# A change to a kernel

A Trainium2 kernel in raw Bass. Each change is traced through the code before it is run; then its result is given, and at the end why.

## The inputs

From the reference program:

~~~python
D_MODEL = 1024
BATCH = 1
SEQ = 256
DEPTH = 2
CHUNK = 64
N_MIXERS = 2
D_FF = 2816
PLE_DIM = 256
S5_GROUP = 16
S5_GROUPS = D_MODEL // S5_GROUP
S5_STATE = 64
SB_HEAD_DIM = 64
SB_HEADS = D_MODEL // SB_HEAD_DIM
Q_BLOCK = 128
N_A = (DEPTH + 1) // 2
N_B = DEPTH // 2
EPS = 1e-6
DT_MIN = 1e-3
DT_MAX = 1e-1
kernel_name = 'hybrid_s5_stickbreaking_macaron'
_drawn_inputs = setup_inputs
def setup_inputs(seed: int = 0) -> dict:
    key = jax.random.key(seed)
    ks = jax.random.split(key, 32)
    f32 = jnp.float32
    nrm = lambda k, shape, s: jax.random.normal(k, shape, f32) * s
    gain = lambda k, shape: 1.0 + 0.02 * jax.random.normal(k, shape, f32)
    d_in = D_MODEL ** -0.5
    a_im0 = math.pi * jnp.arange(S5_STATE, dtype=f32)
    return {
        'x': jax.random.normal(ks[0], (BATCH, SEQ, D_MODEL), f32),
        'p': jax.random.normal(ks[1], (DEPTH, BATCH, SEQ, PLE_DIM), f32),
        'ffn1_norm': gain(ks[2], (DEPTH, D_MODEL)),
        'ffn1_w1': nrm(ks[3], (DEPTH, D_MODEL, D_FF), d_in),
        'ffn1_w3': nrm(ks[4], (DEPTH, D_MODEL, D_FF), d_in),
        'ffn1_w2': nrm(ks[5], (DEPTH, D_FF, D_MODEL), D_FF ** -0.5),
        'mix_norm': gain(ks[6], (DEPTH, D_MODEL)),
        'ffn2_norm': gain(ks[7], (DEPTH, D_MODEL)),
        'ffn2_w1': nrm(ks[8], (DEPTH, D_MODEL, D_FF), d_in),
        'ffn2_w3': nrm(ks[9], (DEPTH, D_MODEL, D_FF), d_in),
        'ffn2_w2': nrm(ks[10], (DEPTH, D_FF, D_MODEL), D_FF ** -0.5),
        'ple_norm': gain(ks[11], (DEPTH, D_MODEL)),
        'ple_proj': nrm(ks[12], (DEPTH, PLE_DIM, D_MODEL), PLE_DIM ** -0.5),
        'ple_gate': nrm(ks[13], (DEPTH, D_MODEL, D_MODEL), d_in),
        's5_w_in': nrm(ks[14], (N_A, D_MODEL, D_MODEL), d_in),
        's5_a_re': -0.5 + 0.01 * jax.random.normal(ks[15], (N_A, S5_GROUPS, S5_STATE), f32),
        's5_a_im': a_im0 + 0.01 * jax.random.normal(ks[16], (N_A, S5_GROUPS, S5_STATE), f32),
        's5_log_dt': jax.random.uniform(ks[17], (N_A, S5_GROUPS), f32,
                                        math.log(DT_MIN), math.log(DT_MAX)),
        's5_b_re': nrm(ks[18], (N_A, S5_GROUPS, S5_STATE, S5_GROUP), (2 * S5_GROUP) ** -0.5),
        's5_b_im': nrm(ks[19], (N_A, S5_GROUPS, S5_STATE, S5_GROUP), (2 * S5_GROUP) ** -0.5),
        's5_c_re': nrm(ks[20], (N_A, S5_GROUPS, S5_GROUP, S5_STATE), S5_STATE ** -0.5),
        's5_c_im': nrm(ks[21], (N_A, S5_GROUPS, S5_GROUP, S5_STATE), S5_STATE ** -0.5),
        's5_d': jax.random.normal(ks[22], (N_A, D_MODEL), f32),
        's5_w_glu': nrm(ks[23], (N_A, D_MODEL, 2 * D_MODEL), d_in),
        'sb_w_qkv': nrm(ks[24], (N_B, D_MODEL, 3 * D_MODEL), d_in),
        'sb_w_o': nrm(ks[25], (N_B, D_MODEL, D_MODEL), d_in),
        'final_norm': gain(ks[26], (D_MODEL,)),
    }
def setup_inputs(seed=0):
    import zlib
    import numpy as np
    out = dict(_drawn_inputs(seed))
    spreads = {}
    factors = {'ffn1_norm': 5.244,
     'mix_norm': 12.838,
     'ffn2_norm': 6.251,
     'ple_norm': 64.0,
     's5_a_re': 64.0,
     's5_b_re': 3.119,
     's5_b_im': 3.188,
     's5_c_re': 3.149,
     's5_c_im': 3.158,
     'final_norm': 7.837}
    for name, (base, spread) in spreads.items():
        noise = np.random.default_rng([zlib.crc32(name.encode()), seed]).standard_normal(out[name].shape)
        drawn = base * np.exp(spread * noise) if base else spread * noise
        out[name] = __import__('jax').numpy.asarray(drawn.astype(out[name].dtype))
    for name, factor in factors.items():
        out[name] = (out[name] * factor).astype(out[name].dtype)
    return out
~~~

## The kernel

This version passes the check below. Parts that the changes do not touch are left out, as marked.

~~~python
from contextlib import ExitStack
import concourse.bass as bass
from concourse import mybir
F32 = mybir.dt.float32
F32R = mybir.dt.float32r
BF16 = mybir.dt.bfloat16
ALU = mybir.AluOpType
ACT = mybir.ActivationFunctionType
P = 128
EPS = 1e-6
HALF = [0, 0, 1, 0, 1, 0, 1, 0, 1, 0]
TURN = 6.28125, 0.0019354820251464844, -1.7484556e-07
# ... lines 13 to 15 left out
        self.kind, self.layer = kind, layer
# ... lines 17 to 28 left out
    for index, (kind, layer) in enumerate(kinds):
# ... lines 30 to 35 left out
def hybrid_trunk(nc, x, p, ffn1_norm, ffn1_w1, ffn1_w3, ffn1_w2, mix_norm, ffn2_norm, ffn2_w1, ffn2_w3, ffn2_w2,
                 ple_norm, ple_proj, ple_gate, s5_w_in, s5_a_re, s5_a_im, s5_log_dt, s5_b_re, s5_b_im,
                 s5_c_re, s5_c_im, s5_d, s5_w_glu, sb_w_qkv, sb_w_o, final_norm, out, kinds=KINDS):
    _, T, D = x.shape
    DFF = ffn1_w1.shape[2]
    KD = D // P
    TB = T // P
    NG = DFF // 256
    NB = KD // 2
    RING = 3
# ... lines 46 to 49 left out
    H, S = s5_b_re.shape[3], s5_b_re.shape[2]
    NQ = D // (2 * H)
    TAU, NC = 4, T // 4
    QG = 8
# ... lines 54 to 58 left out
    with ExitStack() as ctx:
# ... lines 60 to 70 left out
        def sem(name):
            return ctx.enter_context(nc.semaphore(name))
# ... lines 73 to 78 left out
        squares = sb("squares", [P, 2, 2, T])
        square_sum = sb("square_sum", [P, 2, T])
# ... lines 81 to 88 left out
        b_n = sb("b_n", [P, 2, T])
        silu = sb("silu", [P, 2, T])
        prod = sb("prod", [P, 2, T])
# ... lines 92 to 103 left out
        ident = sb("ident", [P, P])
# ... lines 105 to 111 left out
        z_ops = sb("z_ops", [P, 2, NB, 4, T], F32R, at=spot["w_in_state"])
        turn_cos = sb("turn_cos", [P, NQ, NC])
        turn_sin = sb("turn_sin", [P, NQ, NC])
# ... lines 115 to 123 left out
        scratch = sb("scratch", [P, 2, 512], at=spot["p_hi"])
# ... lines 125 to 133 left out
        drop_both = sb("drop_both", [P, DEPTH, 2, HW], F32R, at=mixer + 12 * KD * T + 20 * DEPTH * HW)
# ... lines 135 to 137 left out
        bank = [ctx.enter_context(nc.psum_tensor(f"bank{b}", [P, 2, T], F32)) for b in range(2)]
        stat = ctx.enter_context(nc.psum_tensor("stat", [P, 512], F32))
        misc = ctx.enter_context(nc.psum_tensor("misc", [P, 512], F32))
# ... lines 141 to 159 left out
        state_zeroed, state_first = sem("state_zeroed"), sem("state_first")
        turns_ready = sem("turns_ready")
        block_done, block_skip = sem("block_done"), sem("block_skip")
        block_first, block_taken = sem("block_first"), sem("block_taken")
        turned_done, turned_taken = sem("turned_done"), sem("turned_taken")
        u_scaled, u_placed = sem("u_scaled"), sem("u_placed")
# ... lines 166 to 172 stand in the diff
        z_done, abs_done, exp_done, log_done = sem("z_done"), sem("abs_done"), sem("exp_done"), sem("log_done")
        drop_done, drop_masked = sem("drop_done"), sem("drop_masked")
        drop_hi_done, drop_lo_done = sem("drop_hi_done"), sem("drop_lo_done")
        exponent_done, att_done, o_done = sem("exponent_done"), sem("att_done"), sem("o_done")
        gain_turned = sem("gain_turned")
# ... lines 178 to 180 left out
        op_hi_done, op_lo_done = sem("op_hi_done"), sem("op_lo_done")
# ... lines 182 to 198 left out
        def gain_col(st, k):
            i = (8 if st.kind == "final" else 2 * norm_of[st.kind] + st.layer) * KD + k
# ... lines 201 to 204 left out
            return buf[:, n % RING, :].rearrange("p (k c) -> p k c", k=4)
        GATE, OUT = 0, 1
        GLU = [(w, j, half) for half in range(2) for j in range(NB) for w in (GATE, OUT) if (w, j) != (OUT, NB - 1)] + \
              [(OUT, NB - 1, half) for half in range(2)]
        glu_bank = [[bank[0], bank[1], acc[2], stat], [acc[0], acc[1], acc[3], misc]]
# ... lines 210 to 228 stand in the diff
        y_bank = [stat, acc[0].rearrange("p a t -> p (a t)"), stat, misc]
        def c_half(b, i, e):
            t = acc[b].rearrange("p a t -> p (a t)").rearrange("p (q e h) -> p q e h", e=2, h=H)
            return c_in[S * e:S * e + S, i, 16 * b:16 * b + 16, :], t[S * i:S * i + S, :, e, :]
        z_set = [o.u + 1 for o in stages if o.kind == "s5"]
        def peeled(nxt):
            return 3 if nxt.kind == "s5" else 1
        def block_at(c):
            i = c - (CHUNKS["ffn1"] - 4 - NQ // 2 + 1)
            return (i // 2, i % 2) if 0 <= i < NQ // 2 else (None, None)
        def operand(u, k):
            if u in z_set:
                return [z_ops[:, i, k // 2, k % 2, :] for i in range(2)]
# ... lines 242 to 252 left out
        def _(sp):
            def load(n, slot, src, shape_k):
                if not isinstance(n, int) or n >= RING:
                    sp.wait_ge(lo_done, n - (RING - 1))
                dst = raw[:, slot, :]
                if shape_k:
                    dst = raw[:, slot, 0:src.shape[1] * src.shape[2]].rearrange("p (k c) -> p k c", k=src.shape[1])
                sp.dma_start(dst, src).then_inc(raw_landed[slot], 16)
            def load_s5_parameters():
# ... lines 262 to 264 left out
                sp.dma_start(s5_rows[:, 3, 0:2 * H], s5_d[0].rearrange("(q c) -> q c", q=NQ)).then_inc(s5_landed, 16)
                for i, c in enumerate((s5_c_re, s5_c_im)):
                    sp.dma_start(c_rows[:, :, i], c[0].rearrange("(k g) h p -> (g h) k p", k=KD)).then_inc(c_landed, 16)
# ... lines 268 to 352 left out
        def _(pool):
# ... lines 354 to 400 left out
            def link(ins):
                links[0] += 1
                ins.then_inc(pool_step, 1)
                pool.wait_ge(pool_step, links[0])
# ... lines 405 to 414 left out
            def s5_parameters():
                lam_re, lam_im, dt, skip_col, decay_log, angle, mag, cos, sin, fr, fi, t0, t1, t2 = range(14)
                A, F, E = 14, 22, 30
# ... lines 418 to 457 left out
                for tau in range(TAU):
# ... lines 459 to 461 left out
                    both(w_in_state, 0, tau, ALU.subtract)
                    tt(xy[0], p_re, b_in[:, 1])
                    tt(xy[1], p_im, b_in[:, 0])
                    both(w_in_state, 1, tau, ALU.add)
                pool.wait_ge(state_zeroed, 4)
                for j in range(1, TAU + 1):
                    if j == TAU:
# ... lines 469 to 472 left out
                    both(w_state_out, 0, j, ALU.add)
                    tt(xy[0], c_in[:, 1], p_re)
                    tt(xy[1], c_in[:, 0], p_im)
                    both(w_state_out, 1, j, ALU.subtract)
# ... lines 477 to 480 left out
                e_re, e_im = sm(E), sm(E + 1)
                product(e_re, e_im, sm(cos), sm(sin), sm(cos), sm(sin), sm(t0), sm(t1))
                product(sm(fr), sm(fi), e_re, e_im, e_re, e_im, sm(t0), sm(t1))
                link(pool.memset(turn_cos[:, :, 0:1], 1.0))
                link(pool.memset(turn_sin[:, :, 0:1], 0.0))
                n, cur, new = 1, (sm(fr), sm(fi)), (e_re, e_im)
                while n < NC:
                    xn = [tmp[:, i, 0:NQ * n].rearrange("p (q c) -> p q c", c=n) for i in range(2)]
                    product(turn_cos[:, :, n:2 * n], turn_sin[:, :, n:2 * n], turn_cos[:, :, 0:n], turn_sin[:, :, 0:n],
                            over(cur[0], n), over(cur[1], n), *xn)
                    product(*new, *cur, *cur, sm(t0), sm(t1))
# ... lines 492 to 517 stand in the diff
        def _(act):
            for i, src in enumerate(norms):
                act.dma_start(gain_rows[2 * i * KD:2 * (i + 1) * KD, :], src.rearrange("l (k p) -> (l k) p", p=P))\
                    .then_inc(gains_landed, 16)
            act.dma_start(gain_rows[8 * KD:9 * KD, :], final_norm.rearrange("(k p) -> k p", p=P))\
                .then_inc(gains_landed, 16)
            def split_hi(n, slot, uses, width=1024):
# ... lines 525 to 527 left out
                act.activation(w_hi[:, slot, 0:width], raw[:, slot, 0:width], ACT.Copy).then_inc(hi_done, 1)
# ... lines 529 to 531 left out
            def prep(v, u, banks=range(NB)):
                for b in banks:
                    act.wait_ge(x_new, 4 * v + b + 1)
                    if u is not None:
                        for k in (2 * b, 2 * b + 1):
                            act.activation(op_hi[:, HALF[u], k, :], xT[:, k, :], ACT.Copy,
                                           scale=gain_col(stages[v], k)).then_inc(op_hi_done, 1)
                    if b >= 2 or v > 0:
                        act.wait_ge(squares_used, 4 * v + 2 * (b >= 2))
                    act.activation(squares[:, b % 2], xT[:, 2 * b:2 * b + 2, :], ACT.Square).then_inc(squared, 1)
            def ffn(st, nxt):
# ... lines 543 to 548 left out
                def do_g_hi(g, half):
                    act.wait_ge(prod_done, base + g + 1)
                    act.activation(g_hi[:, half], prod[:, :, :], ACT.Copy).then_inc(g_hi_done, 1)
# ... lines 552 to 597 left out
            def ffn_in_two(st, nxt):
                n0, base = st.n0, NG * st.f
                def copy_low(h, n):
                    act.wait_ge(pe_done, n)
                    act.activation(low_part[:, h], pairs[h][:, :, 1, :], ACT.Copy).then_inc(low_copied, 1)
                for g in range(NG):
# ... lines 604 to 619 left out
                    act.activation(g_all[:, 2 * g:2 * g + 2, 0, :], prod[:, :, :], ACT.Copy).then_inc(g_hi_done, 1)
# ... lines 621 to 649 left out
            def s5_in():
                act.wait_ge(s5_landed, 16 * 4)
                act.activation(s5_rows[:, 2, :].rearrange("q (e p) -> q e p", e=2),
                               dt_rows[:, :].unsqueeze(2).broadcast_to([NQ, 2, S]), ACT.Copy).then_inc(rows_spread, 1)
            def s5_take():
                act.wait_ge(s5_turned, 1)
                act.activation(small[:, 2, :], misc[:, P + NQ * 2:P + NQ * 3], ACT.Exp).then_inc(small_ready, 1)
# ... lines 657 to 660 left out
            def c_take():
                act.wait_ge(c_turned, 2)
                for i in range(2):
                    for e in range(2):
                        dst, src = c_half(1, i, e)
                        ins = act.activation(dst, src, ACT.Copy, scale=1.0 - 2 * i)
                ins.then_inc(c_ready, 1)
            def zero_state(i):
                half = w_state_out[:, 1, 16 * i:16 * i + 16].rearrange("p q t e h -> p (q t e h)")
                act.activation(half.rearrange("p (n c) -> p n c", c=P), zeros_b[:, :].unsqueeze(1).broadcast_to([P, 20, P]),
                               ACT.Copy).then_inc(state_zeroed, 1)
            def first_state():
                act.wait_ge(state_zeroed, 4)
                act.wait_ge(c_ready, 2)
                for e in range(2):
                    r = slice(64 * e, 64 * e + 64)
                    for part in range(2):
                        act.activation(w_state_out[r, part, :, 0, e, :], c_in[r, part], ACT.Copy).then_inc(state_first, 1)
# ... lines 679 to 686 left out
            def s5_blocks(c):
# ... lines 688 to 692 left out
                for quad in (2, 3):
                    r = slice(32 * quad, 32 * quad + 32)
                    act.activation(o[r, :, 32 * quad:P], o[0:32, :, 0:P - 32 * quad], ACT.Copy).then_inc(block_taken, 1)
                act.wait_ge(turned_done, 2 * i + 1)
                act.activation(w_in_state[:, 0, 4 * i:4 * i + 4].rearrange("p q t e h -> p (q t e h)"), stat[:, :],
                               ACT.Copy).then_inc(turned_taken, 1)
            def s5(st, nxt):
                n0, zu = st.n0, st.u + 1
                scaled_u = scratch[:, 1, :].rearrange("p (k c t) -> p k c t", k=2, t=TAU)
                def place(j):
                    act.wait_ge(u_scaled, j + 1)
                    for quad in (2, 3):
                        for tau in range(TAU):
                            src = scaled_u[32 * quad:32 * quad + 32, :, :, tau]
# ... lines 707 to 731 stand in the diff
                            act.wait_ge(pe_done, n0 + i + 1)
                            if st.e or j:
                                act.wait_ge(gated, st.e + j)
                            gate = glu_bank[GATE][j]
                            if j == NB - 1:
                                gate = gate.rearrange("p (k t) -> p k t", k=2)
# ... lines 738 to 740 left out
            def attention(st, nxt):
                n0, o_set = st.n0, st.u + 1
                split(n0 + 3)
                for half in range(2):
# ... lines 745 to 748 left out
                    for tb in range(TB):
                        act.activation(val[:, tb, 512 * half:512 * half + 512], val_bank[half][tb], ACT.Copy,
# ... lines 751 to 755 left out
                for s in range(STEPS):
# ... lines 757 to 768 left out
                    if 0 <= h < NH:
# ... lines 770 to 772 left out
                        act.activation(drop_both[:, h % DEPTH, 0], drop[:, h % DEPTH], ACT.Copy).then_inc(drop_hi_done, 1)
# ... lines 774 to 780 left out
                    if 0 <= h and h % 2:
                        act.wait_ge(o_done, h + 1)
                        act.activation(op_hi[:, HALF[o_set], h // 2, :], acc[2 + h // 2 % 2][:, 0, :], ACT.Copy)\
                            .then_inc(op_hi_done, 1)
# ... lines 785 to 798 left out
            act.activation(gain[:, :], misc[:, 0:9 * KD], ACT.Copy).then_inc(gain_ready, 1)
# ... lines 800 to 822 left out
        def _(dve):
            def split_lo(n, slot, width=1024):
                dve.wait_ge(hi_done, n + 1)
                dve.tensor_tensor(w_lo[:, slot, 0:width], raw[:, slot, 0:width], w_hi[:, slot, 0:width].bitcast(F32),
                                  ALU.subtract).then_inc(lo_done, 1)
# ... lines 828 to 830 left out
            def op_low(v, u, b):
                if u is None:
                    return
                for k in (2 * b, 2 * b + 1):
                    dve.wait_ge(op_hi_done, KD * u + k + 1)
# ... lines 836 to 862 left out
            def c_take():
                dve.wait_ge(c_turned, 1)
                for i in range(2):
                    for e in range(2):
                        dst, src = c_half(0, i, e)
# ... lines 868 to 870 left out
            def link(ins, wait=True):
                links[0] += 1
                ins.then_inc(dve_step, 1)
                if wait:
                    dve.wait_ge(dve_step, links[0])
# ... lines 876 to 957 left out
            def ffn_in_two(st, nxt):
# ... lines 959 to 981 left out
                def residual(j):
# ... lines 983 to 991 left out
                    dve.tensor_tensor(xj, xj, b_n[:, :, :], ALU.add).then_inc(x_new, 1)
# ... lines 993 to 1023 left out
            def p_low(q):
                dve.wait_ge(p_hi_done, q + 1)
                dve.tensor_tensor(p_lo[:, :, :], misc[:, :].rearrange("p (k t) -> p k t", k=2), p_hi[:, :, :].bitcast(F32),
                                  ALU.subtract).then_inc(p_lo_done, 1)
            def ple(st, nxt):
# ... lines 1029 to 1037 left out
                for j in range(NB):
# ... lines 1039 to 1041 left out
                    dve.tensor_tensor(a_n[:, :, :], ple_bank[j][:, :, :], r_bc, ALU.mult).then_inc(gate_taken, 1)
# ... lines 1043 to 1045 left out
                    dve.tensor_tensor(b_n[:, :, :], proj_bank[j][:, :, :], silu[:, :, :], ALU.mult).then_inc(gated, 1)
# ... lines 1047 to 1049 left out
                    dve.tensor_tensor(xj, xj, b_n[:, :, :], ALU.add).then_inc(x_new, 1)
# ... lines 1051 to 1060 left out
            def s5_blocks(c):
# ... lines 1062 to 1072 left out
                dve.tensor_tensor(kk[0:32, :, 0:32], kk[0:32, :, 0:32], skip[:, 4 * i:4 * i + 4, :], ALU.add)\
# ... lines 1074 to 1077 left out
            def s5(st, nxt):
                n0, zu, v, u = st.n0, st.u + 1, nxt.v, nxt.u
                scaled_u = scratch[:, 1, :].rearrange("p (k c t) -> p k c t", k=2, t=TAU)
                def place(j):
# ... lines 1082 to 1084 left out
                    dve.tensor_tensor(scratch[:, 1, :].rearrange("p (k t) -> p k t", k=2), bank[j % 2][:, :, :], r_bc, ALU.mult)\
                        .then_inc(u_scaled, 1)
                    dve.wait_ge(u_scaled, j + 1)
                    for quad in (0, 1):
                        for tau in range(TAU):
                            src = scaled_u[32 * quad:32 * quad + 32, :, :, tau]
                            dst = u_steps[32 * tau:32 * tau + 32, 8 * j:8 * j + 8, :]
# ... lines 1092 to 1103 stand in the diff
                    stat_mean(st.v)
                    stat_diag(st.v)
                def row():
                    stat_row(st.v)
                    dve.wait_ge(r_row_ready, st.v + 1)
                def turn_back(g):
                    cos, sin, _ = tables(g)
# ... lines 1111 to 1113 left out
                    if g:
                        dve.wait_ge(state_im, g)
                        dve.wait_ge(state_re, g)
                    link(dve.tensor_tensor(A, x_re, cos, ALU.mult), wait=False)
                    link(dve.tensor_tensor(B, x_im, sin, ALU.mult), wait=False)
                    link(dve.tensor_tensor(C, x_im, cos, ALU.mult), wait=False)
                    link(dve.tensor_tensor(E, x_re, sin, ALU.mult))
                    link(dve.tensor_tensor(A, A, B, ALU.add), wait=False)
                    dve.tensor_tensor(C, C, E, ALU.subtract).then_inc(x_back, 1)
                def scan(g):
                    cos, sin, fall = tables(g)
                    dve.wait_ge(dve_step, links[0])
                    dve.tensor_tensor_scan(B, fall, A, 0.0, ALU.mult, ALU.add).then_inc(scanned, 1)
                    dve.wait_ge(x_back, g + 1)
                    dve.tensor_tensor_scan(E, fall, C, 0.0, ALU.mult, ALU.add).then_inc(scanned, 1)
                    dve.wait_ge(scanned, 2 * g + 2)
                    link(dve.tensor_tensor(A, B, cos, ALU.mult), wait=False)
                    link(dve.tensor_tensor(C, E, sin, ALU.mult))
# ... lines 1132 to 1137 stand in the diff
                        op_low(v, u, GLU[i - 9][1])
                    for kind, *g in DVE_WORK.get(i, []):
                        {"mean": mean, "row": row, "place": place, "back": turn_back, "scan": scan, "low": z_low}[kind](*g)
                    if i >= 8:
                        which, j, half = GLU[i - 8]
                        if half and which == OUT:
# ... lines 1144 to 1148 left out
                            dve.tensor_tensor(b_n[:, :, :], y[:, :, :], silu[:, :, :], ALU.mult).then_inc(gated, 1)
# ... lines 1150 to 1152 left out
                            dve.tensor_tensor(xj, xj, b_n[:, :, :], ALU.add).then_inc(x_new, 1)
                split(n0 + 26)
                op_low(v, u, NB - 1)
            def attention(st, nxt):
                n0, o_set = st.n0, st.u + 1
                def take_kq(j, which):
                    dve.wait_ge(pe_done, n0 + 10 + 4 * j + 2 * which)
                    dst = (kT, qT)[which][:, 2 * j:2 * j + 2, :]
                    if which:
                        op = dve.scalar_tensor_tensor(out=dst, in0=bank[1][:, :, :], scalar=SCALE, in1=r_bc,
                                                      op0=ALU.mult, op1=ALU.mult)
                    else:
                        op = dve.tensor_tensor(dst, bank[0][:, :, :], r_bc, ALU.mult)
                    op.then_inc(bank_taken, 2)
                def take_out(j):
                    xj = xT[:, 2 * j:2 * j + 2, :]
                    dve.wait_ge(x_new, 4 * nxt.v)
                    dve.tensor_tensor(xj, xj, out_bank[j][:, :, :], ALU.add).then_inc(x_new, 1)
# ... lines 1171 to 1184 left out
                for s in range(STEPS):
# ... lines 1186 to 1196 left out
                    if 0 <= h < NH:
                        dve.wait_ge(drop_hi_done, h + 1)
                        dve.tensor_tensor(drop_both[:, h % DEPTH, 1], drop[:, h % DEPTH],
                                          drop_both[:, h % DEPTH, 0].bitcast(F32), ALU.subtract).then_inc(drop_lo_done, 1)
                    h = s - 3
                    if 0 <= h and h % 2:
                        dve.wait_ge(op_hi_done, KD * o_set + h // 2 + 1)
                        dve.tensor_tensor(op_lo[:, HALF[o_set], h // 2, :], acc[2 + h // 2 % 2][:, 0, :],
                                          op_hi[:, HALF[o_set], h // 2, :].bitcast(F32), ALU.subtract)\
                                              .then_inc(op_lo_done, 1)
# ... lines 1207 to 1253 left out
        def _(pe):
# ... lines 1255 to 1258 left out
            def stat_sum(v):
                pe.wait_ge(sum_ready, v + 1)
                for tb in range(TB):
                    mm = pe.matmul(stat[:, tb:tb + 1], square_sum[:, 0, tb * P:(tb + 1) * P], ones[:, 0:1],
                                   start=True, stop=True)
                mm.then_inc(sum_col, 1)
            def last_sum(v):
                pe.wait_ge(sum_ready, v + 1)
                for i, tile in enumerate((square_sum[:, 0], squares[:, 1, 0], squares[:, 1, 1])):
                    if i == 1:
                        pe.wait_ge(squared, 4 * v + 4)
                    for tb in range(TB):
                        mm = pe.matmul(stat[:, tb:tb + 1], tile[:, tb * P:(tb + 1) * P], ones[:, 0:1],
                                       start=i == 0 and tb == 0, stop=i == 2, skip_group_check=True)
                mm.then_inc(sum_col, 1)
            def stat_spread(v):
                for tb in range(TB):
                    pe.wait_ge(diag_ready, TB * v + tb + 1)
                    mm = pe.matmul(stat[:, 256 + tb * P:256 + (tb + 1) * P], ones[:, :], r_diag[:, tb, :],
                                   start=True, stop=True)
                mm.then_inc(r_spread, 1)
            def chunk_a(n, slot, half, o, u, ready=True, hooks={}, kks=range(4)):
                pe.wait_ge(lo_done, n + 1)
                for kk in kks:
                    k = 4 * half + kk
                    if not ready:
                        pe.wait_ge(op_lo_done, KD * u + k + 1)
                    for m in range(2):
                        wh, wl = (w[:, slot, (kk * 2 + m) * P:(kk * 2 + m + 1) * P] for w in (w_hi, w_lo))
                        mm = products(o[:, m, :], wh, wl, *operand(u, k), k == 0 and m == 0, k == KD - 1)
                    if kk == 3:
                        mm.then_inc(pe_done, 1)
                    if k in hooks:
                        hooks[k]()
            def open_acc():
                for b in range(NB):
                    pe.matmul(acc[b][:, 0, 0:2], zeros_b[:, :], zeros_b[:, 0:2], start=True, stop=True,
                              skip_group_check=True)
# ... lines 1297 to 1299 left out
            def ple(st):
                n0, u = st.n0, st.u
                pe.wait_ge(p_lo_done, st.q + 1)
                for early in (True, False):
                    for kt in range(2):
# ... lines 1305 to 1308 left out
                        for m in range(KD - 2) if early else (KD - 2, KD - 1):
                            wh, wl = (w[:, (n0 + kt) % RING, m * P:(m + 1) * P] for w in (w_hi, w_lo))
                            mm = products(proj_bank[m // 2][:, m % 2, :], wh, wl, p_hi[:, kt, :], p_lo[:, kt, :],
                                          kt == 0 and m % 2 == 0, kt == 1)
                        if not early:
                            mm.then_inc(pe_done, 1)
# ... lines 1315 to 1319 left out
            def s5_turn():
# ... lines 1321 to 1327 left out
                for k in range(KD):
                    mm = pe.transpose(acc[k // 4].rearrange("p a t -> p (a t)")[:, P * (k % 4):P * (k % 4) + P],
                                      c_rows[:, k].rearrange("p i s -> p (i s)"), ident[:, :])
                    if k % 4 == 3:
                        mm.then_inc(c_turned, 1)
            def s5_blocks(c):
# ... lines 1334 to 1340 left out
                if not second:
                    pe.wait_ge(block_taken, 4 * i)
                    pe.wait_ge(turned_taken, 2 * i)
                    for q in range(4):
                        for part in range(2):
                            lhs = w_in_state[:, part, 4 * i + q, TAU - 1, :, :].rearrange("p e h -> p (e h)")
                            rhs = w_state_out[:, part, 4 * i + q, 0:TAU].rearrange("p t e h -> p (t e h)")
                            mm = pe.matmul(misc[0:32, P * q:P * q + P], lhs, rhs, start=part == 0, stop=part == 1)
                    mm.then_inc(block_done, 1)
                pe.wait_ge(turned_taken, 2 * i + second)
                for q in range(4):
                    mm = pe.transpose(stat[:, P * q:P * q + P], w_in_state[:, second, 4 * i + q].rearrange("p t e h -> p (t e h)"),
                                      ident[:, :])
                mm.then_inc(turned_done, 1)
            def s5(st):
# ... lines 1356 to 1358 left out
                def state_in(g, part):
# ... lines 1360 to 1363 left out
                    o = x_bank(g)[part]
                    for q in range(QG):
                        w = w_in_state[:, part, QG * g + q].rearrange("p t e h -> p (t e h)")
                        mm = pe.matmul(o[:, NC * q:NC * q + NC], w, u_steps[:, QG * g + q, :], start=True, stop=True)
                    if part:
                        mm.then_inc(s_in_done, 1)
# ... lines 1370 to 1376 stand in the diff
                        qq = QG * g + q
                        pe.matmul(y_bank[g][:, NC * q:NC * q + NC], within[qq // 16][:, qq % 16, :], u_steps[:, qq, :],
                                  start=q == 0, stop=False, skip_group_check=True)
                def state_out(g, part):
                    pe.wait_ge((state_re, state_im)[part], g + 1)
                    states = squares[:, part].rearrange("p a t -> p (a t)")
                    for q in range(QG):
                        w = w_state_out[:, part, QG * g + q, 1:TAU + 1].rearrange("p t e h -> p (t e h)")
                        mm = pe.matmul(y_bank[g][:, NC * q + 1:NC * q + NC], w, states[:, NC * q:NC * q + NC - 1], start=False,
# ... lines 1386 to 1392 stand in the diff
                def at(i):
                    h = 4 * (i % 2) if i < 8 else 4 * GLU[i - 8][2]
                    hooks = {h + k: lambda k=k: between(i, k) for k in range(4)}
                    if i == 1:
                        hooks = {h + 3: lambda: stat_sum(st.v)}
                    if i == 2:
                        hooks = {h + 1: lambda: stat_spread(st.v)}
                    return hooks
                for i in range(24):
# ... lines 1402 to 1407 left out
                    else:
# ... lines 1409 to 1413 left out
                        pe.wait_ge(op_lo_done, KD * (u + 1) + 4 * (half + 1))
# ... lines 1415 to 1418 left out
            def head_step(s):
                h = s
                if h < NH:
# ... lines 1422 to 1426 left out
                    pe.matmul(zb[:, 0:T], kT[q0:q0 + DH, j, 0:P], qT[q0:q0 + DH, j, :], start=True, stop=True,
                              skip_group_check=True)
                    pe.matmul(zb[:, T:HW], kT[q0:q0 + DH, j, P:T], qT[q0:q0 + DH, j, P:T], start=False, stop=True,
                              skip_group_check=True).then_inc(z_done, 1)
                h = s - 2
                if 0 <= h < NH:
                    zb = z_bank[h % DEPTH]
                    pe.wait_ge(drop_lo_done, h + 1)
                    def add(o, a, b):
# ... lines 1436 to 1441 left out
                    add(zb[:, T:HW], ident_b[:, :], masked_b[:, :]).then_inc(exponent_done, 1)
                h = s - 3
                if 0 <= h:
# ... lines 1445 to 1447 left out
                    if j >= 2 and h % 2 == 0:
                        pe.wait_ge(op_lo_done, KD * o_set[0] + j - 1)
                    pe.matmul(o, val[:, 0, h * DH:(h + 1) * DH], att[:, h % DEPTH, 0:T], start=True, stop=True,
                              skip_group_check=True)
                    pe.matmul(o[:, P:T], val[:, 1, h * DH:(h + 1) * DH], att[:, h % DEPTH, T:HW], start=False, stop=True,
                              skip_group_check=True).then_inc(o_done, 1)
            o_set = [0]
            def attention(st):
                n0, u = st.n0, st.u
                o_set[0] = u + 1
                for i in range(8):
                    n, half = n0 + i, i // 4
                    pe.wait_ge(lo_done, n + 1)
                    for kk in range(2):
                        k = 2 * (i % 4) + kk
                        if half == 0:
                            pe.wait_ge(op_lo_done, KD * u + k + 1)
                        wh, wl = (w[:, n % RING, kk * 512:(kk + 1) * 512] for w in (w_hi, w_lo))
                        for tb in range(TB):
# ... lines 1467 to 1470 left out
                            mm = pe.matmul(o, xl, wh, start=False, stop=k == KD - 1)
                        if kk == 1:
                            mm.then_inc(pe_done, 1)
# ... lines 1474 to 1480 left out
                for s in range(STEPS):
# ... lines 1482 to 1486 left out
                    elif s < 18:
# ... lines 1488 to 1493 left out
                        pe.wait_ge(op_lo_done, KD * (u + 1) + 4 + 2 * half)
# ... lines 1495 to 1505 left out
            def ffn_in_two(st, nxt):
                n0, base, v, u = st.n0, NG * st.f, st.v, st.u
                def up(n, h, half, ready=True, hooks={}):
                    slot = n % RING
                    pe.wait_ge(lo_done, n + 1)
                    for kk in range(4):
# ... lines 1512 to 1514 left out
                        for m in range(2):
                            cols = slice((kk * 2 + m) * P, (kk * 2 + m + 1) * P)
                            mm = wide(h, m, w_hi[:, slot, cols], w_lo[:, slot, cols], op_both[:, HALF[u], k], k == 0, k == KD - 1)
# ... lines 1518 to 1541 left out
                for j in range(NB):
# ... lines 1543 to 1547 left out
                    for c in range(6):
# ... lines 1549 to 1551 left out
                        for kk in kks:
# ... lines 1553 to 1555 left out
                            for m in range(2):
                                cols = slice((kk * 2 + m) * P, (kk * 2 + m + 1) * P)
                                mm = wide(h, m, w_hi[:, n % RING, cols], w_lo[:, n % RING, cols], g_all[:, f], f == 0,
                                          f == 2 * NG - 1)
                        mm.then_inc(pe_done, 1)
            def turn_p(q):
                pe.wait_ge(p_landed, 16 * (q + 1))
                pe.wait_ge(gain_ready, 1)
                for kt in range(2):
                    for tb in range(TB):
                        mm = pe.transpose(misc[:, kt * T + tb * P:kt * T + (tb + 1) * P],
                                          p_rows[:, tb, kt * P:(kt + 1) * P], ident[:, :])
                mm.then_inc(p_turned, 1)
            def ffn(st, nxt):
# ... lines 1570 to 1580 left out
                def down(n, s, half):
                    for j in range(2):
                        pe.wait_ge(lo_done, n + j + 1)
                        for m in range(KD):
                            mm = down_tile(s, m, j, half)
# ... lines 1586 to 1595 left out
                if nxt.kind == "ple":
                    pe.wait_ge(p_landed, 16 * (nxt.q + 1))
                    pe.wait_ge(gain_ready, 1)
                    for kt in range(2):
                        for tb in range(TB):
                            mm = pe.transpose(misc[:, kt * T + tb * P:kt * T + (tb + 1) * P],
# ... lines 1602 to 1628 left out
                for m in range(KD):
                    for j in range(2):
                        mm = down_tile(n + 6, m, j, 1)
# ... lines 1632 to 1640 left out
            for k in range(KD):
                for tb in range(TB):
                    mm = pe.transpose(acc[k // 2][:, k % 2, tb * P:(tb + 1) * P], rows_in[:, tb, k * P:(k + 1) * P],
# ... lines 1644 to 1650 left out
            for st, nxt in zip(stages, stages[1:] + [None]):
# ... lines 1652 to 1659 left out
                if st.kind == "final":
                    for j in range(NB):
# ... lines 1662 to 1665 left out
                        for tb in range(TB):
                            for k in range(2):
                                mm = pe.transpose(acc[j][:, tb, k * P:(k + 1) * P], x_scaled[:, 2 * j + k, tb * P:(tb + 1) * P],
# ... lines 1669 to 1692 left out
~~~

## The check

Each version is built for the chip and then run in the instruction-level simulator with its race detector on. The run must end, and the outputs must be finite and agree with the reference within bounds. A version can fail by a data race, a semaphore race, a deadlock, NaN or inf, wrong values, a read of memory that it has not written, or a refusal by the build. The simulator fills memory that was never written with NaN and refuses most reads of bytes that still belong to an earlier tile.

## Change 1, to the kernel above

~~~diff
--- before.py
+++ after.py
@@ -166,7 +166,7 @@
         s_in_done, y_done = sem("s_in_done"), sem("y_done")
         dve_step = sem("dve_step")
         scanned, state_re, state_im = sem("scanned"), sem("state_re"), sem("state_im")
-        imag_step = sem("imag_step")
+        z_turned = sem("z_turned")
         x_back = sem("x_back")
         gelu_done = sem("gelu_done")
         bank_taken = sem("bank_taken")
@@ -210,19 +210,19 @@
         BETWEEN = {(3, 2): [("in", 0, 0)], (3, 3): [("in", 0, 1)],
                    (4, 1): [("step", 0)], (4, 3): [("in", 1, 0)],
                    (5, 1): [("in", 1, 1)], (5, 3): [("out", 0, 0)],
-                   (6, 1): [("out", 0, 1)], (6, 3): [("step", 1)],
-                   (7, 1): [("out", 1, 0)], (7, 3): [("out", 1, 1), ("in", 2, 0), ("in", 2, 1), ("step", 2)],
-                   (8, 1): [("in", 3, 0)], (8, 3): [("in", 3, 1)],
-                   (9, 3): [("out", 2, 0)],
-                   (10, 1): [("out", 2, 1)],
-                   (11, 1): [("step", 3)], (11, 3): [("out", 3, 0)],
-                   (12, 1): [("out", 3, 1)]}
+                   (6, 1): [("out", 0, 1)], (6, 3): [("turn", 0), ("step", 1)],
+                   (7, 1): [("in", 2, 0), ("in", 2, 1)],
+                   (7, 3): [("out", 1, 0), ("out", 1, 1), ("step", 2), ("in", 3, 0), ("in", 3, 1), ("turn", 1)],
+                   (9, 1): [("out", 2, 0)], (9, 3): [("out", 2, 1)],
+                   (10, 1): [("turn", 2), ("step", 3)],
+                   (11, 1): [("out", 3, 0)], (11, 3): [("out", 3, 1)],
+                   (12, 1): [("turn", 3)]}
         DVE_WORK = {1: [("mean",)], 2: [("row",), ("place", 0)], 3: [("place", 1), ("back", 0), ("scan", 0)],
                     5: [("back", 1), ("place", 2), ("scan", 1)], 6: [("low", 0)],
-                    7: [("place", 3), ("low", 1), ("back", 2), ("scan", 2)], 8: [("back", 3)], 9: [("scan", 3)],
-                    11: [("low", 2)], 13: [("low", 3)]}
-        ACT_WORK = {2: [("place", 0)], 3: [("place", 1)], 5: [("place", 2)], 6: [("gelu", 0)],
-                    7: [("place", 3), ("gelu", 1)], 10: [("gelu", 2)], 12: [("gelu", 3)]}
+                    7: [("place", 3), ("back", 2), ("low", 1), ("scan", 2)], 8: [("back", 3)], 9: [("scan", 3)],
+                    10: [("low", 2)], 12: [("low", 3)]}
+        ACT_WORK = {2: [("place", 0)], 3: [("place", 1)], 5: [("place", 2)], 6: [("gelu", 0), ("high", 0)],
+                    7: [("place", 3), ("gelu", 1), ("high", 1)], 10: [("gelu", 2), ("high", 2)], 12: [("gelu", 3), ("high", 3)]}
         def x_bank(g):
             return [acc[1].rearrange("p a t -> p (a t)"), acc[2].rearrange("p a t -> p (a t)")] if g == NB - 1 else \
                 [acc[3].rearrange("p a t -> p (a t)"), misc[:, :]]
@@ -492,26 +492,12 @@
                     cur, new, n = new, cur, 2 * n
                 ts(decay[:, :, :], over(sm(mag), NC), 1.0, 0.0)
                 pool.memset(decay[:, :, 0:1], 0.0).then_inc(turns_ready, 1)
-            def s5_mix():
-                for g in range(NQ // QG):
-                    cos, sin = (t[:, QG * g:QG * g + QG, :].rearrange("p q c -> p (q c)") for t in (turn_cos, turn_sin))
-                    pool.wait_ge(scanned, 2 * g + 2)
-                    pool.tensor_tensor(scratch[:, 0, :], b_n.rearrange("p a t -> p (a t)"), sin, ALU.mult)\
-                        .then_inc(imag_step, 1)
-                    s_im = squares[:, 1].rearrange("p a t -> p (a t)")
-                    if g:
-                        pool.wait_ge(y_done, g)
-                    pool.tensor_tensor(s_im, prod.rearrange("p a t -> p (a t)"), cos, ALU.mult).then_inc(imag_step, 1)
-                    pool.wait_ge(imag_step, 2 * g + 2)
-                    pool.tensor_tensor(s_im, s_im, scratch[:, 0, :], ALU.add).then_inc(state_im, 1)
             link(pool.memset(w_in_state[:, :, :, :, :, :], 0.0))
             pool.memset(w_state_out[:, 0, 0:NQ // 2], 0.0).then_inc(state_zeroed, 1)
             for st in stages:
                 norm(st.v)
                 if st.v == 0 and any(o.kind == "s5" for o in stages):
                     s5_parameters()
-                if st.kind == "s5":
-                    s5_mix()
                 if st.kind == "attn":
                     attention()
         @block.scalar
@@ -707,25 +693,22 @@
                             dst = u_steps[32 * tau:32 * tau + 32, 8 * j:8 * j + 8, :]
                             dst = dst.rearrange("p (k j) c -> p k j c", k=2)[:, :, quad, :]
                             act.activation(dst, src, ACT.Copy).then_inc(u_placed, 1)
-                zf = square_sum
                 def gelu(g):
                     act.wait_ge(y_done, g + 1)
                     if g:
-                        act.wait_ge(op_lo_done, KD * zu + 2 * g)
-                    y = y_bank[g].rearrange("p (k j c) -> p k j c", k=2, c=NC)
-                    for quad in range(4):
-                        for tau in range(TAU):
-                            dst = zf[32 * quad:32 * quad + 32].rearrange("p k (c t) -> p k c t", t=TAU)[:, :, :, tau]
-                            act.activation(dst, y[32 * tau:32 * tau + 32, :, quad, :], ACT.Gelu_apprx_tanh)\
-                                .then_inc(gelu_done, 1)
-                    act.wait_ge(gelu_done, 16 * g + 16)
-                    act.activation(z_ops[:, 0, g, 0:2, :], zf[:, :, :], ACT.Copy).then_inc(op_hi_done, 2)
+                        act.wait_ge(z_turned, g)
+                    act.activation(square_sum.rearrange("p a t -> p (a t)"), y_bank[g][:, 0:512], ACT.Gelu_apprx_tanh)\
+                        .then_inc(gelu_done, 1)
+                def high(g):
+                    act.wait_ge(z_turned, g + 1)
+                    act.activation(z_ops[:, 0, g, 0:2, :], y_bank[g][:, 0:512].rearrange("p (k t) -> p k t", k=2), ACT.Copy)\
+                        .then_inc(op_hi_done, 2)
                 for i in range(24):
                     split(n0 + i + 2)
                     if i > 8 and GLU[i - 9][0] == OUT and GLU[i - 9][2]:
                         prep(nxt.v, nxt.u, [GLU[i - 9][1]])
                     for kind, g in ACT_WORK.get(i, []):
-                        {"place": place, "gelu": gelu}[kind](g)
+                        {"place": place, "gelu": gelu, "high": high}[kind](g)
                     if i >= 8:
                         which, j, half = GLU[i - 8]
                         if half and which == GATE:
@@ -1092,12 +1075,11 @@
                             dst = dst.rearrange("p (k j) c -> p k j c", k=2)[:, :, quad, :]
                             dve.tensor_copy(dst, src).then_inc(u_placed, 1)
                 A, B, C, E = (t.rearrange("p a t -> p (a t)") for t in (a_n, b_n, silu, prod))
-                s_re = squares[:, 0].rearrange("p a t -> p (a t)")
-                zf = square_sum
+                s_re, s_im = (squares[:, i].rearrange("p a t -> p (a t)") for i in range(2))
                 def z_low(g):
                     dve.wait_ge(op_hi_done, KD * zu + 2 * g + 2)
-                    dve.tensor_tensor(z_ops[:, 1, g, 0:2, :], zf[:, :, :], z_ops[:, 0, g, 0:2, :].bitcast(F32), ALU.subtract)\
-                        .then_inc(op_lo_done, 2)
+                    dve.tensor_tensor(z_ops[:, 1, g, 0:2, :], y_bank[g][:, 0:512].rearrange("p (k t) -> p k t", k=2),
+                                      z_ops[:, 0, g, 0:2, :].bitcast(F32), ALU.subtract).then_inc(op_lo_done, 2)
                 def tables(g):
                     return (t[:, QG * g:QG * g + QG, :].rearrange("p q c -> p (q c)") for t in (turn_cos, turn_sin, decay))
                 def mean():
@@ -1132,6 +1114,10 @@
                     if g:
                         dve.wait_ge(y_done, g)
                     dve.tensor_tensor(s_re, A, C, ALU.subtract).then_inc(state_re, 1)
+                    dve.wait_ge(state_re, g + 1)
+                    link(dve.tensor_tensor(A, B, sin, ALU.mult), wait=False)
+                    link(dve.tensor_tensor(C, E, cos, ALU.mult))
+                    dve.tensor_tensor(s_im, A, C, ALU.add).then_inc(state_im, 1)
                 for i in range(24):
                     split(n0 + i + 2)
                     if i > 8 and GLU[i - 9][0] == OUT and GLU[i - 9][2]:
@@ -1370,7 +1356,7 @@
                 def step_out(g):
                     pe.wait_ge(r_row_ready, st.v + 1)
                     if g == 2:
-                        pe.wait_ge(gelu_done, 16)
+                        pe.wait_ge(op_lo_done, KD * (u + 1) + 2)
                     if g == 3:
                         pe.wait_ge(x_back, 3)
                     for q in range(QG):
@@ -1386,7 +1372,18 @@
                                        stop=part == 1, skip_group_check=True)
                     if part:
                         mm.then_inc(y_done, 1)
-                work = {"in": state_in, "step": step_out, "out": state_out}
+                def turn(g):
+                    pe.wait_ge(gelu_done, g + 1)
+                    z = square_sum.rearrange("p a t -> p (a t)").rearrange("p (k j c) -> p k j c", k=2, c=NC)
+                    o = y_bank[g][:, 0:512].rearrange("p (k c t) -> p k c t", k=2, t=TAU)
+                    for d in range(TAU):
+                        for tau in range(TAU):
+                            quad = (tau + d) % 4
+                            r, q = slice(32 * tau, 32 * tau + 32), slice(32 * quad, 32 * quad + 32)
+                            mm = pe.matmul(o[q, :, :, tau], ident[r, r], z[r, :, quad, :], start=True, stop=True,
+                                           skip_group_check=True)
+                    mm.then_inc(z_turned, 1)
+                work = {"in": state_in, "step": step_out, "out": state_out, "turn": turn}
                 def between(i, k):
                     for kind, *which in BETWEEN.get((i, k), []):
                         work[kind](*which)
~~~

### Trace

1. Hunks in order.
   - Semaphore `imag_step` goes and `z_turned` comes.
   - `BETWEEN` is rescheduled with `("turn", g)`. `DVE_WORK` and `ACT_WORK` gain or move `low`, `back` and `high`.
   - Pool's `s5_mix` and its call go. It used `scanned`, `y_done`, scratch[:, 0] and squares[:, 1].
   - ACT `gelu` becomes one op into `square_sum` (`gelu_done` +1), and `high` copies `y_bank[g]` into `z_ops`.
   - DVE `z_low` reads `y_bank[g]`. DVE `scan` now computes `s_im`.
   - `step_out(2)` waits on `op_lo_done`.
   - PE `turn(g)` is added, sixteen 32x32 matmuls into `y_bank[g]`.

2. Does `turn` reproduce the old permutation? The old code put `y[32*tau.., k, quad, c]` at partitions 32*quad, column k*256+4c+tau. The new one views `square_sum` as (k=2, j=4, c=64) = 512 columns and writes `o[q, :, :, tau]` from `z[r, :, quad, :]`. The view `(k c t)` gives k*256+4c+tau. For d=0..3 and tau=0..3, quad=(tau+d)%4 covers all 16 pairs. `ident[r, r]` is a 32x32 identity and symmetric. `high` and `z_low` split the 512 columns as k, t=256. The mapping is identical.

3. Are the operands legal? K=32, M=32, N=128 fp32 output columns, and one bank holds 512. Row starts are 0/32/64/96, and so are output starts. The Trainium skill's TensorE page names those four as tile positions. Stationary and moving operands are both fp32, `ident` and `square_sum`. ACT and DVE may read PSUM, and `z_low` has only one PSUM input.

4. Does `start=True` sixteen times in one bank lose data? The PSUM page says the flag clears written bits over bank x quadrant and leaves the data. No matmul of `turn` accumulates, so each overwrites its own stride-4 columns and the earlier columns stay. This closes.

5. Can row tiles collide? At d=0 the four outputs are quadrants 0,1,2,3. At d=1 they are 1,2,3,0. Quadrant 1 is written by tau=1 (position 1), then by tau=0 (position 4). The PSUM page reports an error when writes from different row tiles overlap in one bank x quadrant. The nearest reuse of a quadrant is three matmuls later, and no semaphore separates them. The TensorE page says matmuls start and end in program order, which orders the stream but does not exclude overlap on silicon. The bytes are disjoint, so no value is affected in ordered execution. This stays a residual risk.

6. Is `turn` ordered against the bank's users? `gelu(g)` waits `y_done` g+1, reads the bank, then increments `gelu_done`. `turn` waits `gelu_done` g+1. `high` waits `z_turned` g+1. `z_low` waits `op_hi_done` KD*zu+2g+2. For `square_sum`, gelu(1) waits `z_turned` 1, so turn(0)'s reads are over. For g=0 the earlier reader is `stat_sum`, which precedes y_done 1 on PE.

7. Who reuses the y banks?
   - stat: `step_out(2)` waits `op_lo_done` KD*(u+1)+2, which is z_low(0).
   - acc[0] (g=1) is retaken by (OUT,0) at i=9, after the printed wait KD*(u+1)+4 in that branch, which is z_low(1).
   - stat (g=2) is retaken by (GATE,3) at i=14, needing lo_done n0+15. DVE issues that at i=13, after low 2 at i=10.
   - misc (g=3) is retaken at i=22, when half 1 has waited +8.
   - The x banks: acc[1] and acc[2] are read by back 3 at DVE i=8 and retaken at i=11 and i=12, whose splits are DVE i=10 and i=11.

8. DVE `scan`. Old s_im = B*sin + E*cos. New A=B*sin, C=E*cos, sum A+C, the same. Before A and C are overwritten the code waits `state_re` g+1, so s_re's reads are finished. `link(..., wait=False)` followed by a waiting `link` reaches the full `dve_step`, covering both products. For g>0, `y_done` g precedes the s_im write, protecting PE's reads of squares[:, 1]. For g=0, squares[:, 1] was read by the norm's sum, which precedes the PE statistic and the row that feeds `place` and `back`. `turn_back(g)` waits `state_im` g, now raised by DVE, once per g as before, before overwriting A..E.

9. Does anything deadlock at i=5..7?
   - DVE scan(1) (i=5) waits y_done 1, given at PE (6,1). Chunk 6 needs lo_done n0+7, already issued at i=5.
   - At (6,3), turn(0) waits gelu(0), on ACT i=6 behind split n0+8, which needs only earlier chunks.
   - DVE low 0 (i=6) waits high(0), which waits turn(0).
   - At (7,1), in 2 needs place 2 and back 1, both DVE i=5.
   - At (7,3), `pe_done` n0+8 is issued before the hook (kk==3 first), so place 3 runs. out 1 has state_re/state_im 2, step 2 has z_low(0), and in 3 needs place 3, which precedes low 1 on DVE and gelu 1 on ACT. Then turn(1) has gelu(1), since y_done is 2 and z_turned is 1. Only then can low 1 end, then scan 2.
   No cycle appears.

10. Later trips. Chunk 8 needs z_low(1), available. At (9,1) and (9,3), out 2 needs scan 2 (DVE i=7). DVE scan 3 (i=9) waits y_done 3 from (9,3), and chunk 9's split n0+10 was issued at i=8. At (10,1), turn(2) needs gelu(2) on ACT i=10, whose y_done 3 exists. step 3 needs x_back 3, done. At (11,1) and (11,3), out 3 uses scan 3. At (12,1), turn(3) needs gelu(3) on ACT i=12 with y_done 4. DVE low 3 is i=12. The hook offset is h=0 for i=8..14, so every entry is called.

11. Removal of the Pool block: could Pool's next norm rewrite `square_sum` early? It needs `squared` from prep at ACT i=17, which follows x_new of DVE i=16 and pe_done of chunk 16, later than turn(3). ACT's rewrite of squares is behind the same chain. Scratch[:, 0] loses a user only. The `s_in` waits of lines 1360 to 1363 are left out, but the moves above meet place and back orders either way.

12. Weighing: the arithmetic matches, every shared bank has a printed or queue-derived order, and the schedule runs to the end. The riskiest new access is `turn` overwriting `y_bank[g]` after ACT has read it, closed by `pe.wait_ge(gelu_done, g + 1)`. The remaining doubt is the row-tile overlap inside one bank. The forecast is a pass.

Verdict before the run: it passes the check (chance of passing: 72 in 100).

### Result

The version failed with a data race.

~~~text
PsumBankConflict: PSUM bank conflict (core 0): PE WRITE(stat) and the earlier PE WRITE(stat) both use PSUM bank 6, partitions 32-63, and nothing orders them: the earlier instruction is PE instruction #1980 and engine PE is only synchronized with PE instructions through #1966. PSUM collision: two Tensor Engine matmuls from different row tiles (stationary operands at SBUF partitions 32 and 0, tiling mode 32x32) write the same PSUM bank quadrant (partitions 32-63 and 32-63) without ordering. The PE array runs different row tiles of one tiling mode concurrently; on trn2 this is NRT error 1004 (PSUM_COLLISION) at 4 or more fp32 columns per matmul and silently wrong sums at 1-2 columns.
Prior Instruction I-6409 :  PE Matmult out=[dt.float32@stat_set+16385:[[512, 32], [4, 128]]] in=[dt.float32@square_sum_55_set+16448:[[512, 32], [256, 2], [1, 64]], dt.float32@ident_79_set+4128:[[128, 32], [1, 32]]] start_tensor_calc=True stop_tensor_calc=True tile_size=(32, 32) tile_position=(32, 32) 
Current Instruction I-6412 :  PE Matmult out=[dt.float32@stat_set+16384:[[512, 32], [4, 128]]] in=[dt.float32@square_sum_55_set+64:[[512, 32], [256, 2], [1, 64]], dt.float32@ident_79_set:[[128, 32], [1, 32]]] start_tensor_calc=True stop_tensor_calc=True tile_size=(32, 32) tile_position=(0, 32) 
~~~

## Trying a fix

Step 5 found this: bank 6, partitions 32-63, receives I-6409 from row tile 32 (tau=1, d=0), then I-6412 from row tile 0 (tau=0, d=1), unordered. Every `turn` matmul must share one row tile; full-depth operands supply that without extra waits.

~~~diff
--- before.py
+++ after.py
@@ -1381,5 +1381,5 @@
                             quad = (tau + d) % 4
                             r, q = slice(32 * tau, 32 * tau + 32), slice(32 * quad, 32 * quad + 32)
-                            mm = pe.matmul(o[q, :, :, tau], ident[r, r], z[r, :, quad, :], start=True, stop=True,
+                            mm = pe.matmul(o[q, :, :, tau], ident[:, r], z[:, :, quad, :], start=True, stop=True,
                                            skip_group_check=True)
                     mm.then_inc(z_turned, 1)
~~~

With `ident[:, r]` and `z[:, :, quad, :]` each matmul contracts all 128 rows, so no two row tiles exist. Column r of the identity still selects the same 32 rows; the other products are zero, since `gelu` fills all of `square_sum` with finite values. Output shape and counts stay. The new risk is a 128-row, 32-column tile at output partitions 32 to 96, which the tile rules allow. A later schedule fault could have been hidden, but a pass is likelier. Chance of passing: 85 in 100.

The patched version passed the check.

The run confirms that `turn` with operands of all 128 rows ends without the conflict and with outputs within bounds; it was not run on a chip. The patch cures the fault and adds no wait. The cause's "must share one row tile" is too strong: a wait on PE's completed matmuls between the `d` rounds would also order the writes.

## Why change 1 failed

The rule is in the Trainium skill's PSUM page as in the message: unordered writes from different row tiles of one tiling mode may not share a bank and quadrant, whatever their columns. Before the change ACT did this permutation with 32-row copies into `square_sum`, so the permutation put no 32-row matmul on a y bank. A chip would be harmed too: each matmul writes 128 fp32 columns, above the measured error threshold (this kernel: not run on a chip).

The trace in hindsight. Step 5 found the very pair and counted the distance of three correctly. It then let the pair go with "The bytes are disjoint, so no value is affected in ordered execution" and called it "a residual risk". Disjoint columns are no defence under a rule keyed on bank and quadrant. Program order is no defence either: the Trainium skill's TensorE page has matmuls of different row tiles starting about 4 ns apart and running concurrently, against about 53 ns of streaming for 128 columns at 2.4 GHz. That was enough to decide the case before the run.

Step 3 checked the four tile positions as legal one by one, which does not establish that they may share a bank. Step 12's "every shared bank has a printed or queue-derived order" contradicts step 5, and it named the handover from `gelu` as the riskiest access instead of the sixteen writes among themselves.

The permutation in step 2 and the written-bits argument in step 4 stand. Step 7 dates some splits one trip late: DVE calls `split(n0 + i + 2)` at trip i, so `lo_done` n0+15 for chunk 14 comes at i=12, not 13, and the splits for chunks 11 and 12 come at i=9 and i=10. Step 10 has the same slip: the split for chunk 9 comes at i=7, not 8. The conclusions hold, because low 2 (i=10) and back 3 (i=8) still come first, and the split for chunk 9 still precedes scan 3 (i=9).

To carry over. When a change adds matmuls with K below 128 whose operands start at different partitions, list row tile, bank and output quadrant for each. Two different row tiles of one tiling mode on one bank quadrant with no wait or explicit drain between them are a collision, even with disjoint columns and PE program order.
